# A change to a kernel

A Trainium2 kernel in Tile. Each change is traced through the code before it is run; then its result is given, and at the end why.

## The inputs

From the reference program:

~~~python
D_MODEL = 1024
BATCH = 1
SEQ = 512
DEPTH = 1
N_ATT_HEADS = 8
HEAD_DIM = 64
ATT_WIDTH = N_ATT_HEADS * HEAD_DIM
Q_BLOCK = 128
CONV_WIDTH = 512
CONV_K = 3
N_GROUPS = 4
EXPERTS_PER_GROUP = 4
N_EXPERTS = N_GROUPS * EXPERTS_PER_GROUP
TOP_K_IN_GROUP = 2
D_EXPERT = 256
PLE_DIM = 256
EPS = 1e-6
NEG_INF = -1e30
PROJ_SIZES = (ATT_WIDTH, ATT_WIDTH, ATT_WIDTH, N_ATT_HEADS,
              CONV_WIDTH, CONV_WIDTH, CONV_WIDTH, D_MODEL, D_MODEL)
PROJ_WIDTH = 3 * ATT_WIDTH + N_ATT_HEADS + 3 * CONV_WIDTH + 2 * D_MODEL
GRID_W = 64
CTX_LEN = 256
RET_HEADS = 8
RET_QK_DIM = 64
RET_V_DIM = 128
RET_QK_WIDTH = RET_HEADS * RET_QK_DIM
RET_V_WIDTH = RET_HEADS * RET_V_DIM
CHUNK = 128
ROPE_BASE = 10000.0
FOURIER_GROUPS = 4
FOURIER_GROUP_DIM = 128
FOURIER_WIDTH = FOURIER_GROUPS * FOURIER_GROUP_DIM
Q_OFF = 0
K_OFF = Q_OFF + RET_QK_WIDTH
V_OFF = K_OFF + RET_QK_WIDTH
G_OFF = V_OFF + RET_V_WIDTH
F_OFF = G_OFF + RET_V_WIDTH
IN_COLS = F_OFF + FOURIER_WIDTH
def setup_inputs(seed=0):
    out = dict(first_inputs(seed))
    for name, value in second_inputs(seed + 1).items():
        if name != "x":
            out[name + "_2"] = value
    return out
def setup_inputs(seed=0):
    import zlib
    import numpy as np
    out = dict(_drawn_inputs(seed))
    spreads = {}
    factors = {'q_norm_g': 4.123,
     'k_norm_g': 5.447,
     'b_rg': 6.3,
     'b_re': 7.76,
     'ple_norm_g': 6.836,
     'b_mod_2': 6.312,
     'norm1_w_2': 6.115,
     'b_branch_gate_2': 39.984,
     'norm2_w_2': 4.328,
     'conv_b_2': 8.0}
    for name, (base, spread) in spreads.items():
        noise = np.random.default_rng([zlib.crc32(name.encode()), seed]).standard_normal(out[name].shape)
        drawn = base * np.exp(spread * noise) if base else spread * noise
        out[name] = __import__('jax').numpy.asarray(drawn.astype(out[name].dtype))
    for name, factor in factors.items():
        out[name] = (out[name] * factor).astype(out[name].dtype)
    return out
~~~

## The kernel

This version passes the check below. Parts that the changes do not touch are left out, as marked.

~~~python
from collections import deque
from contextlib import nullcontext
from itertools import chain, islice
import numpy as np
import concourse.bass as bass
import concourse.tile as tile
from concourse import mybir
from concourse._compat import with_exitstack
F32 = mybir.dt.float32
F32R = mybir.dt.float32r
BF16 = mybir.dt.bfloat16
I32 = mybir.dt.int32
AF = mybir.ActivationFunctionType
ALU = mybir.AluOpType
AX = mybir.AxisListType
PSUM = bass.MemoryType.PSUM
DRAM = bass.MemoryType.DRAM
P = 128
S = 512
D = 1024
NT = S // P
KT = D // P
EPS = 1e-6
CAP = 96
MORE = -(-(S - CAP) // CAP)
NEG = -1e30
DEEP = 3
R_F = 0.7
R_ATT0 = 0.33
A_ATT0 = -1.6
R_ATT = 0.5 * 4
R_G1 = 0.1
R_RET = 1.5 / 4
R_FOUR = 0.37
R_G2 = 0.15
C_LATE = 1
N1 = ()
D1 = (0,)
ON3 = (1,)
ON4 = (1,)
ON5 = (1,)
def constants():
    f = np.float32
    i = np.arange(P, dtype=np.float64)
    eye = np.eye(P)
    causal = np.where(i[None, :] > i[:, None], NEG, 0.0)
    tri = (i[:, None] < i[None, :]).astype(np.float64)
    iota = np.broadcast_to(i[None, :], (P, P))
# ... lines 49 to 77 left out
MISC = {}
# ... lines 79 to 83 left out
MISC_W = _o
def weave(main, side, ratio, drain=True, acc=0.0):
    for _ in main:
        acc += ratio
        while side is not None and acc >= 1.0:
            acc -= 1.0
            next(side, 0)
        yield 1
    if side is not None and drain:
        yield from side
def interleave(main, side, ratio, drain=True, acc=0.0):
    for _ in weave(main, side, ratio, drain, acc):
        pass
def run(gen, side=None, ratio=0.0, acc=0.0):
    interleave(gen, side, ratio, False, acc)
class Feed:
    def __init__(self, deep):
        self.deep, self.todo, self.done, self.no = deep, deque(), deque(), 0
    def plan(self, jobs):
        n = len(jobs)
        self.todo.extend(zip(range(self.no, self.no + n), jobs))
        self.no += n
        return deque(range(self.no - n, self.no))
    def take(self, nos, n=1, deep=None):
        while self.todo and len(self.done) < max(n, deep or self.deep):
            i, job = self.todo.popleft()
            self.done.append((i, job()))
        res = [self.done.popleft() for _ in range(n)]
        assert [i for i, _ in res] == [nos.popleft() for _ in range(n)]
        return [r for _, r in res]
@with_exitstack
def fused_blocks(ctx, tc, a, out, probe=None, upto=99):
    nc = tc.nc
    pe, act, dve, pool, sp = nc.tensor, nc.scalar, nc.vector, nc.gpsimd, nc.sync
    if probe is None:
        probe = lambda *k: None
    cst = ctx.enter_context(tc.tile_pool(name="cst", bufs=1))
    big = ctx.enter_context(tc.tile_pool(name="big", bufs=6))
    mid = ctx.enter_context(tc.tile_pool(name="mid", bufs=5))
    unit = ctx.enter_context(tc.tile_pool(name="unit", bufs=35))
    tiny = ctx.enter_context(tc.tile_pool(name="tiny", bufs=12))
    wraw = ctx.enter_context(tc.tile_pool(name="wraw", bufs=3))
    whl = ctx.enter_context(tc.tile_pool(name="whl", bufs=4))
    psm = ctx.enter_context(tc.tile_pool(name="psm", bufs=4, space=PSUM))
    pss = ctx.enter_context(tc.tile_pool(name="pss", bufs=2, space=PSUM))
    pst = ctx.enter_context(tc.tile_pool(name="pst", bufs=2, space=PSUM))
    drm = ctx.enter_context(tc.tile_pool(name="drm", bufs=1, space=DRAM))
    def A(name, dt=F32):
        return big.tile([P, 2048], dt, tag="A", name=name)
    def T(name, dt=F32, w=1024):
        return mid.tile([P, w], dt, tag="T", name=name)
    def B(name, dt=F32, w=512):
        return unit.tile([P, w], dt, tag="B", name=name)
    def sm(name, w, dt=F32, parts=P):
        return tiny.tile([parts, w], dt, tag="s" if w <= 16 else "l", name=name)
    def pmm(name):
        return psm.tile([P, 512], F32, tag="mm", name=name)
    def psd(name):
        return pss.tile([P, 512], F32, tag="sd", name=name)
    def ptr(name):
        return pst.tile([P, 512], F32, tag="tp", name=name)
    def v3(ap, k):
        return ap.rearrange("p (k c) -> p k c", k=k)
    def bc(ap, shape):
        return ap.to_broadcast(shape)
    def split(src, hi, lo, eng=None):
        act.copy(hi, src)
        return (eng or dve).tensor_tensor(lo, src, hi.bitcast(F32), op=ALU.subtract)
    def new_hl():
        return [whl.tile([P, 1024], F32R, tag=u, name="w" + u) for u in ("hi", "lo")]
    def wsplit(src, n):
        hi, lo = new_hl()
        if len(src.shape) == 3:
            k = src.shape[1]
            split(src, v3(hi[:, :n], k), v3(lo[:, :n], k))
        else:
            split(src, hi[:, :n], lo[:, :n])
        return hi, lo
    def mm3(ps, x, y, first, last):
        pe.matmul(ps, x[0], y[0], start=first, stop=False)
        pe.matmul(ps, x[0], y[1], start=False, stop=False)
        pe.matmul(ps, x[1], y[0], start=False, stop=last)
    def wrows(w, c0, c1):
        return lambda kt, n: w[kt * P:(kt + n) * P, c0:c1].rearrange("(k p) c -> p k c", p=P)
    def new_raw(own=True):
        return wraw.tile([P, 2048], F32, tag="raw", name="raw") if own else A("raw_a")
    def tok_raw(pieces, kt, n):
        raw = new_raw()
        rv = v3(raw[:, :n * 512], n)
        for off, wd, rows in pieces:
            sp.dma_start(rv[:, :, off:off + wd], rows(kt, n))
        return raw
    feed = Feed(DEEP)
    def tok_gemm(acts, pieces, ktn, evac, nt=NT, last=0, pre=None):
# ... lines 178 to 182 left out
        raw = [pre]
        def load(i):
            kt, n, s, m = subs[i]
            if s == 0 and (i or pre is None):
                raw[0] = tok_raw(pieces, kt, n)
            return wsplit(raw[0][:, s * 512:(s + m) * 512], m * 512)
        nos = feed.plan([lambda i=i: load(i) for i in range(len(subs))])
        def steps():
            ps = [pmm("ps_tok") for _ in range(nt)]
            def mul(t, i, w):
                kt, n, s, m = subs[i]
                for j in range(m):
                    k = kt + s + j
                    mm3(ps[t], [v[:, t * P:(t + 1) * P] for v in acts[k]],
                        [v[:, j * 512:(j + 1) * 512] for v in w], k == 0, k == ktn - 1)
            for i in range(first):
                w, = feed.take(nos)
                for t in range(nt):
                    mul(t, i, w)
                    if i == len(subs) - 1:
                        evac(t, ps[t])
                    yield 1
            if last:
                ws = feed.take(nos, last)
                for t in range(nt):
                    for i, w in enumerate(ws):
                        mul(t, first + i, w)
                    evac(t, ps[t])
                    yield 1
        return steps()
    def feat_plan(pieces):
        rv = []
        def load(m):
            if m == 0:
                rv.append(v3(new_raw(), 8))
                for k0, n, off, wd, rows in pieces:
                    sp.dma_start(rv[0][:, k0:k0 + n, off:off + wd], rows(0, n))
            return [v3(u, 8) for u in wsplit(rv[0][:, :, m * P:(m + 1) * P], 1024)]
        return feed.plan([lambda m=m: load(m) for m in range(2)])
    def feat_step(nos, acts, name):
        w, = feed.take(nos)
        ps = pmm(name)
        yield from feat_mm(ps, w, acts)
        return ps
    def feat4(w, evac, acts):
        raw = [None]
        def load(i):
            q, s = divmod(i, 2)
            if s == 0:
                raw[0] = v3(new_raw(), 4)
                sp.dma_start(raw[0], wrows(w, q * 512, q * 512 + 512)(0, 4))
            return [v3(u, 4) for u in wsplit(raw[0][:, :, s * 256:(s + 1) * 256], 1024)]
        nos = feed.plan([lambda i=i: load(i) for i in range(4)])
        def steps():
            for i in range(4):
                ws, = feed.take(nos)
                for m in range(2):
                    ps = pmm("ps_f4")
                    yield from feat_mm(ps, [u[:, :, m * P:(m + 1) * P] for u in ws], acts)
                    evac(2 * i + m, ps)
        return steps()
    def keep(dst):
        def f(m, ps):
            o = B("kept")
            act.copy(o, ps)
            dst.append(o)
        return f
    def gate_merge(wcols, bias, acts, first, second, dst):
        nos = [feat_plan([(0, KT, 0, 256, wcols(i, mp * 256, mp * 256 + 256))]) for mp in range(4) for i in range(2)]
        def steps():
# ... lines 253 to 266 left out
    def feat_mm(ps, w, acts):
        n = len(acts)
        for k in range(n):
            mm3(ps, [v[:, k, :] for v in w], acts[k], k == 0, k == n - 1)
            if k % 2:
                yield 1
    misc = cst.tile([P, MISC_W], F32, name="misc")
    def C(name):
        return misc[:, MISC[name][0]:MISC[name][1]]
    ident = C("eye")
    xA = [A("x0"), A("x1")]
    xin = a["x"][0]
    def load_x(dst, t):
        sp.dma_start(dst[t // 2][:, (t % 2) * D:(t % 2 + 1) * D], xin[t * P:(t + 1) * P, :])
    def rows_of(x2):
        return [x2[t // 2][:, (t % 2) * D:(t % 2 + 1) * D] for t in range(NT)]
    def bcast_row(name, row):
        g = T(name)
        sp.dma_start(g, row.partition_broadcast(P))
        return g
    mhalf = cst.tile([P, 16], F32, name="mhalf")
    dve.memset(mhalf, -0.5)
    one = cst.tile([P, 1], F32, name="one")
    dve.memset(one, 1.0)
    first_ss = [[cst.tile([P, 1], F32, name=f"first_ss{i}{t}") for t in range(NT)] for i in range(2)]
    def rsqrt(ss, w, more=None):
        e = sm("rs_e", w)
        if more is None:
            pool.tensor_scalar(e, ss, EPS, None, op0=ALU.add)
        else:
            pool.tensor_scalar(e, ss, more, EPS, op0=ALU.add, op1=ALU.add)
        r = sm("rs_r", w)
        pool.tensor_tensor(r, e, mhalf[:, :w], op=ALU.pow)
        return r
    def sq_sum(x, ss=None):
        junk = B("junk", BF16, x.shape[-1])
        if ss is None:
            ss = sm("ss", 1)
        act.activation(junk, x, AF.Square, scale=1.0 / 32.0, accum_out=ss)
        return ss
    def first_half(which):
        return lambda t, x, ins=None: sq_sum(x[:, :D // 2], first_ss[which][t])
    def row_rstd(x, part=None):
        if part is None:
            return rsqrt(sq_sum(x), 1)
        return rsqrt(sq_sum(x[:, D // 2:]), 1, part)
    class NormT:
        def __init__(self, gain=None, keep=None, over=None, cols=None, on_act=(), on_dve=()):
            self.gain, self.cols, self.keep, self.on_act, self.on_dve = gain, cols, keep, on_act, on_dve
            if keep is not None:
                return
            if over is not None:
                self.hi, self.lo, self.acts = over.hi, over.lo, over.acts
                return
            self.hi = [A("nt_hi", F32R) for _ in range(2)]
            self.lo = [A("nt_lo", F32R) for _ in range(2)]
            self.acts = [(v3(self.hi[k // 4], 4)[:, k % 4, :], v3(self.lo[k // 4], 4)[:, k % 4, :])
                         for k in range(KT)]
        def behind(self, t, x, part, ins, then=None):
            if t:
                with tc.issue_after(ins.ins):
                    self.turn(t - 1, self.last)
                    if then is not None:
                        then(t - 1)
            self.last = self.do(t, x, part, t < NT - 1)
            if then is not None and t == NT - 1:
                then(t)
        def do(self, t, x, part=None, later=False):
            r = row_rstd(x, part)
            xs = []
            for h in range(2):
                xn = B("xn")
                c = slice(512 * h, 512 * h + 512)
                xs.append(xn)
                if self.cols is None:
# ... lines 342 to 345 left out
                else:
                    act.activation(xn, x[:, c], AF.Copy, scale=r)
                if self.keep is not None:
                    sp.dma_start(self.keep[t * P:(t + 1) * P, c], xn)
# ... lines 350 to 352 left out
        def turn(self, t, xs):
            self.tile = []
            for h, xn in enumerate(xs):
                pt = ptr("pt_n")
                for j in range(4):
                    pe.transpose(pt[:, j * P:(j + 1) * P], xn[:, j * P:(j + 1) * P], ident)
                if self.cols is not None:
                    y = B("xg")
                    for j in range(4):
                        cj = slice(j * P, j * P + P)
                        g, s = [None if u is None else u[:, 4 * h + j:4 * h + j + 1] for u in self.cols]
                        if h in self.on_act:
                            act.activation(y[:, cj], pt[:, cj], AF.Identity, scale=g, bias=0.0 if s is None else s)
                        elif s is None:
                            dve.tensor_scalar(y[:, cj], pt[:, cj], g, None, op0=ALU.mult)
# ... lines 368 to 370 left out
                if self.keep is not None:
# ... lines 372 to 374 left out
                    continue
                split(v3(pt, 4), v3(self.hi[h], 4)[:, :, t * P:(t + 1) * P],
                      v3(self.lo[h], 4)[:, :, t * P:(t + 1) * P])
    w_in = a["w_in"][0]
    w_q, w_k, w_v = ([(0, 512, wrows(w_in, c, c + 512))] for c in (0, 512, 1024))
# ... lines 380 to 391 left out
    g_attn = cst.tile([P, KT], F32, name="g_attn")
    pt = ptr("pt_g")
    pe.transpose(pt[:, :KT], grow[:8, :], ident[:8, :8])
    dve.tensor_copy(g_attn, pt[:, :KT])
    n1 = NormT(cols=(g_attn, None), on_act=N1, on_dve=D1)
    for t, x in enumerate(rows_of(xA)):
        if t == 0:
            first_half(0)(t, x)
        n1.do(t, x, first_ss[0][t] if t == 0 else None)
    hT = n1.acts
    qk = [[None] * NT, [None] * NT]
    def qk_evac(which):
        def f(t, ps):
            n, sq = B("qn"), B("sq")
            act.copy(n, ps)
            act.activation(sq, n, AF.Square, scale=0.125)
            ss = sm("qss", 8)
            s = dve.tensor_reduce(ss, v3(sq, 8), axis=AX.X, op=ALU.add)
            with tc.issue_after(s.ins):
                for scale in late:
                    scale()
            r = rsqrt(ss, 8)
            late[:] = [lambda: dve.tensor_tensor(v3(n, 8), v3(n, 8), bc(r[:, :, None], [P, 8, 64]), op=ALU.mult)]
            if t == NT - 1:
                late.pop()()
            qk[which][t] = n
        late = []
        return f
    vsp = []
    def v_evac(t, ps):
        if not vsp:
            vsp.extend((A("v_hi", F32R), A("v_lo", F32R)))
        split(ps, vsp[0][:, t * 512:(t + 1) * 512], vsp[1][:, t * 512:(t + 1) * 512])
    cq = [B("cq", F32R), B("cq", F32R)]
    ck = [B("ck", F32R), B("ck", F32R)]
    for u in cq + ck:
        act.copy(u, bc(one, [P, 512]))
    bf = cst.tile([8, 1], F32, name="bf")
    fw = B("fw", w=64)
    fwr = B("fwr", F32R, 128)
    gemm_q = tok_gemm(hT, w_q, KT, qk_evac(0), last=3, pre=raw0)
    gemm_k = tok_gemm(hT, w_k, KT, qk_evac(1), last=3)
    gemm_v = tok_gemm(hT, w_v, KT, v_evac)
    run(islice(gemm_q, 2))
    sp.dma_start(bf, a["b_f"].rearrange("o h -> h o"))
    sp.dma_start(v3(fw, KT), w_in[:, 1536:1544].rearrange("(k p) c -> p k c", p=P))
    split(fw, fwr[:, :64], fwr[:, 64:])
    rowsA = B("rowsA", w=P)
    rowsB = B("rowsB", w=P)
    dve.memset(rowsA, 0.0)
    dve.memset(rowsB, 0.0)
    cw2 = a["conv_w_2"][0].rearrange("j (m c) -> j m c", c=P)
    for j in range(2):
        sp.dma_start(rowsA[44 * j:44 * j + 44, :], cw2[j])
    sp.dma_start(rowsA[88:104, :], a["b_branch_gate_2"][0].rearrange("(m c) -> m c", c=P))
    sp.dma_start(rowsA[104:112, :], a["c_2"][0].rearrange("(m c) -> m c", c=P))
    sp.dma_start(rowsA[112:120, :], a["c_ctx_2"].rearrange("(m c) -> m c", c=P))
    for j in range(2):
        sp.dma_start(rowsA[120:121, 64 * j:64 * j + 64], a["q_norm_g"])
        sp.dma_start(rowsA[121:122, 64 * j:64 * j + 64], a["k_norm_g"])
    sp.dma_start(rowsB[0:44, :], cw2[2])
# ... lines 453 to 456 left out
    colsA = cst.tile([P, P], F32, name="colsA")
    colsB = cst.tile([P, P], F32, name="colsB")
    silu_c = cst.tile([P, 16], F32, name="silu_c")
    gq = cst.tile([P, 2], F32, name="gq")
    def columns():
        for r, c in ((rowsA, colsA), (rowsB, colsB)):
            pt = ptr("pt_c")
            pe.transpose(pt[:, :P], r, ident)
            dve.tensor_copy(c, pt[:, :P])
        dve.tensor_scalar(gq[:, 0:1], colsA[:, 120:121], 0.125, None, op0=ALU.mult)
        dve.tensor_copy(gq[:, 1:2], colsA[:, 121:122])
        yield 1
    def cw2col(j, m):
        return colsA[:, 44 * j + m:44 * j + m + 1] if j < 2 else colsB[:, m:m + 1]
    def cb2col(m):
        return colsB[:, 44 + m:45 + m]
    def cw1col(j, m):
        return colsB[:, 88 + 4 * j + m:89 + 4 * j + m]
    def bgcol(m):
        return colsA[:, 88 + m:89 + m]
# ... lines 477 to 482 left out
    rwr = cst.tile([P, 320], F32R, name="rwr")
    split(rwv, *[rwr.rearrange("p (k s c) -> p s k c", k=KT, s=2)[:, i] for i in range(2)])
    rb = cst.tile([P, 20], F32, name="rb")
    sp.dma_start(rb[:, 0:4], a["b_rg"][0].partition_broadcast(P))
    sp.dma_start(rb[:, 4:20], a["b_re"][0].partition_broadcast(P))
    identb = cst.tile([P, P], BF16, name="identb")
    dve.tensor_copy(identb, ident)
    maskb = cst.tile([P, P], BF16, name="maskb")
    dve.tensor_copy(maskb, once[:, 0:128])
    trib = cst.tile([P, P], BF16, name="trib")
    dve.tensor_copy(trib, once[:, 128:256])
    onesb = cst.tile([P, P], BF16, name="onesb")
    dve.memset(onesb, 1.0)
    tokb = cst.tile([P, NT, 2], BF16, name="tokb")
    dve.tensor_copy(tokb, C("tok").rearrange("p (t j) -> p t j", t=NT))
    pick = cst.tile([P, 4], F32R, name="pick")
    pk = sm("pk", 4)
    dve.memset(pk, 0.0)
    for n in (0, 3):
        dve.memset(pk[:, n:n + 1], 1.0)
    act.copy(pick, pk)
    dft1 = [cst.tile([P, 256], F32R, name="dft1_hi"), cst.tile([P, 256], F32R, name="dft1_lo")]
    split(once[:, 768:1024], dft1[0], dft1[1])
    ed = cst.tile([P, 16], F32, name="ed")
    eneg = cst.tile([P, 16], F32, name="eneg")
    dec = cst.tile([P, 8, 8], F32, name="dec")
    g128 = cst.tile([P, 8], F32, name="g128")
    dmat = drm.tile([P, D], F32, name="dmat")
    def decays():
# ... lines 512 to 516 left out
        for i in range(2):
            dve.tensor_tensor(dec[:, 4 * i:4 * i + 4, :], bc(pos[:, 4 * i:4 * i + 4, None], [P, 4, 8]),
                              bc(eneg[:, None, 8 * i:8 * i + 8], [P, 4, 8]), op=ALU.mult)
        act.activation(dec, dec, AF.Exp)
        for i in (0, 4):
            dve.tensor_scalar(dec[:, i, :], dec[:, i, :], 0.125, None, op0=ALU.mult)
        for i in range(2):
            r = slice(64 * i, 64 * i + 64)
            act.activation(g128[r, :], eneg[r, 8 * i:8 * i + 8], AF.Exp, scale=128.0)
        dm = [T("dm_f"), T("dm_b")]
        for i in range(2):
            for h in range(8):
                act.activation(dm[i][:, h * P:(h + 1) * P], once[:, 256 + i * P:384 + i * P], AF.Exp,
                               scale=eneg[:, 8 * i + h:8 * i + h + 1])
            dve.tensor_mul(v3(dm[i], 8), v3(dm[i], 8), bc(once[:, None, 512 + i * P:640 + i * P], [P, 8, P]))
        dve.tensor_add(dm[0], dm[0], dm[1])
        sp.dma_start(dmat, dm[0])
        yield 1
    md = drm.tile([8, D], F32, name="md")
    w_mod = a["w_mod_2"][0]
    def mod_row(acc, bias, norm, dst):
        parts = []
        for n in range(2):
            hi, lo = B("mod_hi", F32R), B("mod_lo", F32R)
            split(acc[:, n * 512:n * 512 + 512], hi, lo)
            parts.append((hi, lo))
        yield 1
        ps = ptr("ps_mod")[:2, :]
        for n in range(2):
            for i, u in enumerate(parts[n]):
                pe.matmul(ps, pick[:, 2 * n:2 * n + 2], u, start=n + i == 0, stop=n + i == 2)
        row = B("mod_row")[:2, :]
        dve.tensor_tensor(row, ps, bias, op=ALU.add)
# ... lines 550 to 552 left out
    def md_cols(name, gain, shift):
        rows = B("md_rows", w=P)
        for i, u in enumerate((gain, shift)):
            sp.dma_start(rows[8 * i:8 * i + 8, :], md[u].rearrange("(k c) -> k c", c=P))
        pt = ptr("pt_c")
        pe.transpose(pt[:, :16], rows[:16, :], ident[:16, :16])
        cols = cst.tile([P, 16], F32, name=name)
        dve.tensor_copy(cols, pt[:, :16])
        return cols[:, :8], cols[:, 8:]
    def halves_of(row):
        return row.rearrange("(q c) -> q c", q=2)
    mod_behind = None
    def mod_block(b):
# ... lines 566 to 572 left out
        for q in range(4):
            rv = v3(new_raw(), 2)
            sp.dma_start(rv, wrows(w_mod, b * D, (b + 1) * D)(2 * q, 2))
            for j in range(2):
                k = 2 * q + j
                for o, ac in zip(who, acc):
                    col = silu_c[:, o + k:o + k + 1]
                    if k == 0:
# ... lines 581 to 584 left out
            if q < 3:
                yield 1
        rows = [mod_row(acc[i], bias, norm, b + 6 * i) for i in range(len(who))]
        for _ in range(2):
            for r in rows:
                next(r, 0)
            yield 1
    hcT = []
    def ctx_norm():
        shc, gc = bcast_row("shc", md[6, :]), bcast_row("gc", md[7, :])
        rows = []
        for t in range(2):
            x = T("ctx_x")
# ... lines 598 to 600 left out
            dve.tensor_add(x, x, shc)
            rows.append(x)
        yield 1
        for kp in range(4):
            pt = ptr("pt_ctx")
            for j in range(2):
                for t in range(2):
                    pe.transpose(pt[:, j * 256 + t * P:j * 256 + (t + 1) * P],
                                 rows[t][:, (2 * kp + j) * P:(2 * kp + j + 1) * P], ident)
            h, l = B("hc_hi", F32R), B("hc_lo", F32R)
            split(pt, h, l)
# ... lines 612 to 614 left out
    def before_ctx():
        act.activation(silu_c, colsA[:, 104:120], AF.Silu)
        yield from decays()
        for b in (0, 1):
            yield from mod_block(b)
    def before_ffn():
        for b in (2, 3, 4, 5):
            yield from mod_block(b)
# ... lines 623 to 625 left out
    def kc_evac(t, ps):
        kcx.append(B("kc"))
        act.copy(kcx[t], ps)
    def kc_decay(t):
        k = kcx[t]
        for q in range(2):
            tmp = B("kdc")
            tv = v3(tmp, 4)
            for i in range(2):
                pool.tensor_tensor(tv[:, :, 64 * i:64 * i + 64], v3(k[:, q * 256:q * 256 + 256], 4),
                                   bc(dec[:, 4 * i + 2 + t, 4 * q:4 * q + 4, None], [P, 4, 64]), op=ALU.mult)
            h, l = B("kdc_hi", F32R), B("kdc_lo", F32R)
            split(tmp, h, l)
            kdc[t].append((h, l))
    def vc_evac(t, ps):
        h, l = B("vc_hi", F32R), B("vc_lo", F32R)
        split(ps, h, l)
        vcx[t].append((h, l))
    def ctx_state(q):
        ps = psd("ps_s0")
        for i in range(4):
            c = slice(i * P, i * P + P)
            for t in range(2):
                mm3(ps[:, c], [v[:, c] for v in kdc[t][q]], [v[:, c] for v in vcx[t][q]], t == 0, t == 1)
        s0 = B("s0")
        act.copy(s0, ps)
        state0.append(s0)
    def ctx_gemm(c):
        return tok_gemm(hcT, [(0, 512, wrows(w_in2, c, c + 512))], KT, kc_evac if c == 512 else vc_evac, 2)
    def forget_gate():
        psf = psd("ps_f")
        for k in range(KT):
            mm3(psf[:8, :], (fwr[:, k * 8:k * 8 + 8], fwr[:, 64 + k * 8:72 + k * 8]), hT[k], k == 0, k == KT - 1)
        z = B("z")
        dve.tensor_scalar(z[:8, :], psf[:8, :], bf, None, op0=ALU.add)
        az = B("az")
        dve.scalar_tensor_tensor(az[:8, :], z[:8, :], -1.0, z[:8, :], op0=ALU.mult, op1=ALU.max)
        act.activation(az[:8, :], az[:8, :], AF.Exp, scale=-1.0)
        act.activation(az[:8, :], az[:8, :], AF.Ln, bias=one[:8, :])
        dve.scalar_tensor_tensor(z[:8, :], z[:8, :], 0.0, az[:8, :], op0=ALU.min, op1=ALU.subtract)
        csum = B("csum")
        zero8 = B("zero8")
        dve.memset(zero8[:8, :], 0.0)
        dve.tensor_tensor_scan(csum[:8, :], z[:8, :], zero8[:8, :], 0.0, op0=ALU.add, op1=ALU.add)
        ch, cl, nh, nl = (B("c_" + s, F32R) for s in ("hi", "lo", "nhi", "nlo"))
        split(csum[:8, :], ch[:8, :], cl[:8, :])
        act.mul(nh[:8, :], ch[:8, :].bitcast(F32), -1.0)
        act.mul(nl[:8, :], cl[:8, :].bitcast(F32), -1.0)
        for i in range(2):
            for d, r, s in ((cq, 0, ch), (cq, 1, cl), (ck, 2, nh), (ck, 3, nl)):
                sp.dma_start(d[i][r:r + 97:32, :].bitcast(F32), s[4 * i:4 * i + 4, :].bitcast(F32))
        yield 1
    qkT = [[], []]
    interleave(gemm_k, chain(forget_gate(), columns()), R_F)
    def qk_turn(hp):
        for w in range(2):
            pt = ptr("pt_qk")
            for t in range(NT):
                pe.transpose(pt[:, t * P:(t + 1) * P], qk[w][t][:, hp * P:(hp + 1) * P], ident)
            h, l = B("qkT_hi", F32R), B("qkT_lo", F32R)
            act.activation(h, pt, AF.Copy, scale=gq[:, w:w + 1])
            dve.scalar_tensor_tensor(l, pt, gq[:, w:w + 1], h.bitcast(F32), op0=ALU.mult, op1=ALU.subtract)
            qkT[w].append((h, l))
    yattT = []
    probs = {}
    def scores(h, qbs=range(4)):
        hp, j = divmod(h, 2)
        rows = slice(64 * j, 64 * j + 64)
        base = slice(32 * (h % 4), 32 * (h % 4) + 4)
        cqh, ckh = cq[h // 4][base, :], ck[h // 4][base, :]
        probs.setdefault(h, [])
        for qb in qbs:
            nk = (qb + 1) * P
            ps = psd("ps_s")
            q = [v[rows, qb * P:nk] for v in qkT[0][hp]]
            k = [v[rows, :nk] for v in qkT[1][hp]]
            mm3(ps[:, :nk], q, k, True, False)
            pe.matmul(ps[:, :nk], cqh[:, qb * P:nk], ckh[:, :nk], start=False, stop=False)
            pe.matmul(ps[:, qb * P:nk], identb, maskb, start=False, stop=True)
            nm = sm("nm", 1)
            dve.tensor_reduce(nm, ps[:, :nk], axis=AX.X, op=ALU.max, negate=True)
            pr = B("pr")
            rs = sm("rs", 1)
            act.activation(pr[:, :nk], ps[:, :nk], AF.Exp, bias=nm, accum_out=rs)
            rr = sm("rr", 1)
            dve.reciprocal(rr, rs)
            dve.tensor_scalar(pr[:, :nk], pr[:, :nk], rr, None, op0=ALU.mult)
            probs[h].append(pr)
    def values(h):
        hp, j = divmod(h, 2)
        rows = slice(64 * j, 64 * j + 64)
        if j == 0:
            yattT.append((B("ya_hi", F32R), B("ya_lo", F32R)))
        yh, yl = yattT[hp]
        pn = probs.pop(h)
        src = {}
        for kbs in ((0,), (1, 3), (2,)):
            pt = ptr("pt_p")
            off = 0
            for kb in kbs:
                for qb in range(kb, 4):
                    pe.transpose(pt[:, off:off + P], pn[qb][:, kb * P:(kb + 1) * P], ident)
                    off += P
            ph, pl = B("p_hi", F32R), B("p_lo", F32R)
            split(pt[:, :off], ph[:, :off], pl[:, :off])
            off = 0
            for kb in kbs:
                w = (4 - kb) * P
                src[kb] = [u[:, off:off + w] for u in (ph, pl)]
                off += w
        yield 1
        if h < 7:
            scores(h + 1, (0, 1))
        yield 1
        ps = psd("ps_y")
        for kb in range(4):
            v = [u[:, kb * 512 + hp * P:kb * 512 + (hp + 1) * P] for u in vsp]
            mm3(ps[:, kb * P:], v, src[kb], kb == 0, kb == 3)
        split(ps[rows, :], yh[rows, :], yl[rows, :])
        yield 1
        if h < 7:
            scores(h + 1, (2, 3))
        yield 1
    def attention_start():
        for hp in range(4):
            qk_turn(hp)
            if hp == 0:
                scores(0)
            yield 1
    def attention():
        for h in range(8):
            yield from values(h)
    yconvT = []
    def conv():
        c0 = {"b": 1544, "c": 2056, "u": 2568}
        nos = {(mp, s): feat_plan([(0, KT, 0, 256, wrows(w_in, c0[s] + mp * 256, c0[s] + mp * 256 + 256))])
               for mp in range(2) for s in "cub"}
        def steps():
            for mp in range(2):
                cc, y = [], []
                for m in range(2):
                    ps = yield from feat_step(nos[mp, "c"], hT, "ps_cc")
                    cc.append(B("cc"))
                    act.copy(cc[m], ps)
                for m in range(2):
                    ps = yield from feat_step(nos[mp, "u"], hT, "ps_cu")
                    u = cc[m]
                    dve.tensor_mul(u, u, ps)
                    f = mp * 2 + m
                    yy = B("yy")
                    dve.tensor_scalar(yy, u, cw1col(2, f), None, op0=ALU.mult)
                    for jj in (1, 0):
                        d = 2 - jj
                        dve.scalar_tensor_tensor(yy[:, d:], u[:, :S - d], cw1col(jj, f), yy[:, d:],
                                                 op0=ALU.mult, op1=ALU.add)
                    y.append(yy)
                for m in range(2):
                    ps = yield from feat_step(nos[mp, "b"], hT, "ps_cb")
                    dve.tensor_mul(y[m], y[m], ps)
                    h, l = B("yc_hi", F32R), B("yc_lo", F32R)
                    split(y[m], h, l)
                    yconvT.append((h, l))
        return steps()
# ... lines 789 to 801 left out
    X = rows_of(xA)
    g_ffn = bcast_row("g_ffn", a["ffn_norm_g"][0])
    h2d = drm.tile([S, D], F32, name="h2d")
    n2 = NormT(g_ffn, keep=h2d)
    def add_evac(n, after=None):
        def f(t, ps):
            xs = X[t][:, n * 512:(n + 1) * 512]
            ins = dve.tensor_add(xs, xs, ps)
            if after is not None:
                after(t, X[t], ins)
        return f
    yd = drm.tile([16 * CAP, D], F32, name="yd")
    wg, wu, wd = a["w_gate"][0], a["w_up"][0], a["w_down"][0]
    chunk_no = [0]
    def expert_raw():
        chunk_no[0] += 1
        return new_raw((chunk_no[0] - 1) % 7 > 3)
    def w8(w):
        return w.rearrange("(p k) c -> p (k c)", k=KT)
    class Expert:
        def __init__(self, e):
            self.e, self.raw, self.parts = e, [], None
        def weights(self):
            e = self.e
            for q in range(2):
                raw = expert_raw()
                for i, w in enumerate((wg, wu)):
                    sp.dma_start(raw[:, 1024 * i:1024 * i + 1024], w8(w[e])[:, 1024 * q:1024 * q + 1024])
                self.raw.append(raw)
        def weights_early(self):
            self.parts = []
            for q in range(4):
                for w in (wg, wu):
                    self.parts.append(B("early"))
                    sp.dma_start(self.parts[-1], w8(w[self.e])[:, 512 * q:512 * q + 512])
        def split_up(self, i):
            if self.parts is None:
                return wsplit(v3(self.raw[i // 2], 2)[:, :, (i % 2) * 512:(i % 2 + 1) * 512], 1024)
            hl = new_hl()
            for j in range(2):
                split(self.parts[2 * i + j], *[u[:, 512 * j:512 * j + 512] for u in hl])
            return hl
        def weights_down(self):
            raw = expert_raw()
            sp.dma_start(v3(raw, 2), wrows(wd[self.e], 0, D)(0, 2))
            self.raw.append(raw)
        def gather(self):
            e = self.e
            self.xg = T("xg")[:CAP, :]
            pool.indirect_dma_start(out=self.xg, out_offset=None, in_=h2d[:, :],
                                    in_offset=bass.IndirectOffsetOnAxis(ap=sidx[:, e:e + 1], axis=0))
        def turn_x(self):
            xg = self.xg
            self.xs = [[B("xgT_hi", F32R), B("xgT_lo", F32R)] for _ in range(2)]
            n = 4 * CAP
            for h in range(2):
                pt = ptr("pt_x")
                for j in range(4):
                    self.turned = pe.transpose(pt[:, j * CAP:(j + 1) * CAP],
                                               xg[:, (4 * h + j) * P:(4 * h + j + 1) * P], ident[:CAP, :CAP])
                self.ready = split(pt[:, :n], *[u[:, :n] for u in self.xs[h]])
        def plan_up(self):
            self.up_nos = feed.plan([lambda i=i: self.split_up(i) for i in range(4)])
        def plan_down(self):
            self.down_nos = feed.plan([lambda i=i: wsplit(self.raw[-1][:, i * 1024:(i + 1) * 1024], 1024)
                                       for i in range(2)])
# ... lines 868 to 881 left out
        def turn(self):
            pt = ptr("pt_h")
            for j in range(2):
                pe.transpose(pt[:, j * CAP:(j + 1) * CAP], self.hid[:, j * P:(j + 1) * P], ident[:CAP, :CAP])
            self.ht = B("hidT", F32R)
            split(pt[:, :2 * CAP], self.ht[:, :2 * CAP], self.ht[:, 256:256 + 2 * CAP])
        def down(self):
            e, ht = self.e, self.ht
            w = feed.take(self.down_nos, 2)
            y = T("y")[:CAP, :]
            for n in range(2):
                ps = pmm("ps_dn")[:CAP, :]
                for k in range(2):
                    mm3(ps, [ht[:, o + k * CAP:o + (k + 1) * CAP] for o in (0, 256)],
                        [v[:, n * 512:n * 512 + 512] for v in w[k]], k == 0, k == 1)
                act.copy(y[:, n * 512:n * 512 + 512], ps)
            act.dma_start(yd[e * CAP:(e + 1) * CAP, :], y)
    gl, el = sm("gl", 16), sm("el", 64)
    glv, elv = v3(gl, NT), v3(el, NT)
    def logits(t):
        ps = psd("ps_r")
        for k in range(KT):
            h, l = n2.tile[k]
            pe.matmul(ps[:, :40], h, rwr[:, 40 * k:40 * k + 40], start=k == 0, stop=False)
            pe.matmul(ps[:, :20], l, rwr[:, 40 * k:40 * k + 20], start=False, stop=k == KT - 1)
        r = sm("rt", 20)
        dve.tensor_tensor(r, ps[:, 0:20], rb, op=ALU.add)
        dve.tensor_tensor(glv[:, t, :], r[:, 0:4], ps[:, 20:24], op=ALU.add)
        dve.tensor_tensor(elv[:, t, :], r[:, 4:20], ps[:, 24:40], op=ALU.add)
    def route(t, x, ins):
        n2.behind(t, x, first_ss[0][t], ins, logits)
# ... lines 913 to 924 left out
    def lead(v, d0):
        m = sm("ld_m", 4)
        dve.tensor_reduce(m, v, axis=AX.X, op=ALU.max)
        d = v3(sm("ld_d", 16), NT)
        dve.tensor_tensor(d, v, bc(m[:, :, None], [P, NT, 4]), op=ALU.subtract)
        q = v3(sm("ld_q", 16), NT)
        dve.scalar_tensor_tensor(q, d, 0.0, kio, op0=ALU.is_equal, op1=ALU.mult)
        f = sm("ld_f", 4)
        dve.tensor_reduce(f, q, axis=AX.X, op=ALU.max)
        o = v3(sm("ld_o", 16), NT)
        dve.tensor_tensor(o, kio, bc(f[:, :, None], [P, NT, 4]), op=ALU.is_equal)
        return m, d, o
    _, gd, og = lead(glv, None)
    ge = cst.tile([P, NT, 4], F32, name="ge")
# ... lines 939 to 948 left out
    z2 = cst.tile([P, NT], F32, name="z2")
# ... lines 950 to 966 left out
    posv = v3(posm, NT)
    def slot_tokens(e0, n, base):
        oh = T("oh", BF16, NT * n * CAP)
        ohv = oh.rearrange("p (t e s) -> p t e s", t=NT, e=n)
# ... lines 971 to 977 left out
        ps = ptr("ps_ix")
# ... lines 979 to 985 left out
    sidx = cst.tile([CAP, 16], I32, name="sidx")
    def slots(e0, n):
        return dve.tensor_copy(sidx[:, e0:e0 + n], slot_tokens(e0, n, 0))
    begun = slots(0, 1)
    with tc.issue_after(begun.ins):
# ... lines 991 to 996 left out
        mosti = cst.tile([P, 1], I32, name="mosti")
# ... lines 998 to 1002 left out
        raw = []
        def load(k):
            if k == 0:
                raw.append(new_raw())
                sp.dma_start(v3(raw[0], 2), wrows(a["w_ple"][0], 0, D)(0, 2))
            return wsplit(raw[0][:, k * 1024:(k + 1) * 1024], 1024)
        nos = feed.plan([lambda k=k: load(k) for k in range(2)])
        def steps():
            w = feed.take(nos, 2)
            for n in range(2):
                for t in range(NT):
                    ps = pmm("ps_ple")
                    for k in range(2):
                        mm3(ps, [v[:, t * P:(t + 1) * P] for v in pT[k]],
                            [v[:, n * 512:n * 512 + 512] for v in w[k]], k == 0, k == 1)
                    ple[t, n] = B("ple")
                    act.copy(ple[t, n], ps)
                    yield 1
        return steps()
    def ple_turn(pv):
        for k in range(2):
            pt = ptr("pt_ple")
            for t in range(NT):
                pe.transpose(pt[:, t * P:(t + 1) * P], pv[:, t, k * P:(k + 1) * P], ident)
            h, l = B("pT_hi", F32R), B("pT_lo", F32R)
            split(pt, h, l)
            pT.append((h, l))
# ... lines 1030 to 1043 left out
    for e in range(16):
# ... lines 1045 to 1064 left out
        if e == 7:
            with tc.issue_after(ex[7].ready.ins):
# ... lines 1067 to 1074 left out
                gates = cst.tile([P, 2, NT], F32, name="gates")
                dve.tensor_mul(gates[:, 0, :], gv, rden)
                dve.tensor_mul(gates[:, 1, :], gates[:, 0, :], z2)
                trow = cst.tile([P, 2, NT], I32, name="trow")
                frow = cst.tile([P, 2, NT], I32, name="frow")
                fgate = cst.tile([P, 2, NT], F32, name="fgate")
# ... lines 1081 to 1107 left out
    yf = drm.tile([16 * MORE * CAP, D], F32, name="yf")
    fid = drm.tile([16 * MORE, CAP], I32, name="fid")
# ... lines 1110 to 1172 left out
    def rows_at(r0):
        return lambda w, c0, c1: lambda kt, n: w[r0 + kt * P:r0 + (kt + n) * P, c0:c1].rearrange(
            "(k p) c -> p k c", p=P)
# ... lines 1176 to 1201 left out
        def steps():
            yield from qkv_steps
            for m in range(2):
                ps = yield from feat_step(gate_nos, h4, "ps_g")
                sg.append(B("sg2"))
                act.activation(sg[m], ps, AF.Silu)
        return steps()
    found = {}
    def fetch(t, i):
        found[t, i] = T("yg")
        pool.indirect_dma_start(out=found[t, i], out_offset=None, in_=yd[:, :],
                                in_offset=bass.IndirectOffsetOnAxis(ap=trow[:, i, t:t + 1], axis=0))
    def combine(t):
        for i in range(2):
            dve.scalar_tensor_tensor(X[t], found[t, i], gates[:, i, t:t + 1], X[t], op0=ALU.mult, op1=ALU.add)
        n3.do(t, X[t])
# ... lines 1218 to 1233 left out
    def pg_evac_of(n):
        def f(t, ps):
            sg = B("sg")
            act.activation(sg, ps, AF.Sigmoid)
            dve.tensor_mul(sg, sg, ple[t, n])
            xs = X[t][:, n * 512:(n + 1) * 512]
            ins = dve.tensor_add(xs, xs, sg)
            if n == 1:
                n4.behind(t, X[t], first_ss[1][t], ins)
            else:
                first_half(1)(t, X[t])
        return f
# ... lines 1246 to 1257 left out
        def rv(i, hh):
            return qkv[:, :, i * P + hh * 64:i * P + hh * 64 + 64]
        qkT = []
# ... lines 1261 to 1274 left out
    def ret_cores():
# ... lines 1276 to 1286 left out
        for o in o_heads:
# ... lines 1288 to 1290 left out
            yield 1
    def ret_head(hd, hh, rv, qkT, v, sg, dmh):
        tq, tk = B("tq"), B("tk")
        for tt, i in ((tq, 0), (tk, 1)):
# ... lines 1295 to 1301 left out
        pt = ptr("pt_qd")
# ... lines 1303 to 1308 left out
        ps = psd("ps_sc")
# ... lines 1310 to 1316 left out
        ps = psd("ps_kv")
# ... lines 1318 to 1339 left out
        ps = [psd("ps_o") for _ in range(2)]
# ... lines 1341 to 1349 left out
        on = B("on")
# ... lines 1351 to 1369 left out
        pt = ptr("pt_o")
# ... lines 1371 to 1378 left out
        raw = []
        def load(i):
            if i == 0:
                raw.append(new_raw())
                sp.dma_start(v3(raw[0], 4), a["k_dft2"].rearrange("(k p) c -> p k c", p=P))
            return wsplit(raw[0][:, i * 1024:(i + 1) * 1024], 1024)
# ... lines 1385 to 1387 left out
            def project():
                f = len(fT)
                ps = yield from feat_step(nos[f // 2], h4, "ps_f2")
                h, l = B("fT_hi", F32R), B("fT_lo", F32R)
                split(ps, h, l)
                fT.append((h, l))
# ... lines 1394 to 1433 left out
    def ret_out():
        nos = [feat_plan([(0, KT, 0, 256, wrows(a["w_ret_out_2"][0], mp * 256, mp * 256 + 256))]) for mp in range(4)]
        def steps():
            for m in range(8):
                ps = yield from feat_step(nos[m // 2], oT, "ps_ro")
                keep(o_ret)(m, ps)
        return steps()
# ... lines 1441 to 1450 left out
    def gated_evac(n, gate, after=None):
        def f(t, ps):
            y = B("gy")
            c = slice(n * 512, n * 512 + 512)
            dve.tensor_mul(y, ps, gate[:, c])
            ins = dve.tensor_add(X[t][:, c], X[t][:, c], y)
            if after is not None:
                after(t, X[t], ins)
        return f
# ... lines 1460 to 1469 left out
    HB = 11
    def ffn_up(m, hidT, toks=(slice(0, S),)):
        nos = feat_plan([(0, KT, 0, P, wrows(w_up, m * P, m * P + P)),
                         (0, KT, P, P, wrows(w_up, 2816 + m * P, 2944 + m * P))])
# ... lines 1474 to 1500 left out
    def finish(t, x, ins):
# ... lines 1502 to 1509 left out
        r = row_rstd(x, first_ss[1][t])
        def scale():
            for h in range(2):
                c = slice(512 * h, 512 * h + 512)
                if t < NT - 1:
                    dve.scalar_tensor_tensor(o[:, c], x[:, c], r, gfin[:, c], op0=ALU.mult, op1=ALU.mult)
                elif h:
                    dve.tensor_scalar(o[:, c], o[:, c], r, None, op0=ALU.mult)
                else:
                    act.activation(o[:, c], o[:, c], AF.Copy, scale=r)
                sp.dma_start(out[0, t * P:(t + 1) * P, c], o[:, c])
# ... lines 1521 to 1545 left out
_INS = ['x', 'p', 'attn_norm_g', 'w_in', 'b_f', 'q_norm_g', 'k_norm_g', 'conv_w', 'w_out_att',
# ... lines 1547 to 1551 left out
_OUTS = [((1, 512, 1024), 'float32')]
def kernel(**inputs):
# ... lines 1554 to 1562 left out
    for name, v in host.items():
        arrays[f"in_{name}_dram"] = v
        args[name] = nc.dram_tensor(f"in_{name}_dram", v.shape, _mybir.dt.from_np(v.dtype), kind="ExternalInput").ap()
    shape, dtype = _OUTS[0]
    out = nc.dram_tensor("out_0_dram", shape, _mybir.dt.from_np(_np.dtype(dtype)), kind="ExternalOutput").ap()
# ... lines 1568 to 1572 left out
~~~

## The check

Each version is built for the chip and then run in the instruction-level simulator with its race detector on. The run must end, and the outputs must be finite and agree with the reference within bounds. A version can fail by a data race, a semaphore race, a deadlock, NaN or inf, wrong values, a read of memory that it has not written, or a refusal by the build. The simulator fills memory that was never written with NaN and refuses most reads of bytes that still belong to an earlier tile. Tile gives a tile its slot at its first write; tiles of one tag take their slots in the order in which the code first writes them, while other ready work may be reordered; a deadlock over slots is found when the kernel is built.

## Change 1, to the kernel above

~~~diff
--- before.py
+++ after.py
@@ -21,7 +21,7 @@
 NT = S // P
 KT = D // P
 EPS = 1e-6
-CAP = 96
+CAP = 64
 MORE = -(-(S - CAP) // CAP)
 NEG = -1e30
 DEEP = 3
@@ -119,7 +119,7 @@
         probe = lambda *k: None
     cst = ctx.enter_context(tc.tile_pool(name="cst", bufs=1))
     big = ctx.enter_context(tc.tile_pool(name="big", bufs=6))
-    mid = ctx.enter_context(tc.tile_pool(name="mid", bufs=5))
+    mid = ctx.enter_context(tc.tile_pool(name="mid", bufs=4))
     unit = ctx.enter_context(tc.tile_pool(name="unit", bufs=35))
     tiny = ctx.enter_context(tc.tile_pool(name="tiny", bufs=12))
     wraw = ctx.enter_context(tc.tile_pool(name="wraw", bufs=3))
~~~

### Trace

1. The diff has two hunks.
   - `CAP` goes from 96 to 64. This touches `MORE`, `yd`, `yf`, `fid`, `sidx`, `oh`, `xg`, `xgT`, `hidT`, `y` and the expert transposes and matmuls.
   - `mid` goes from 5 to 4 buffers. This touches tag "T" only: `shc`, `gc`, `ctx_x`, `dm_f`, `dm_b`, `g_ffn`, `oh`, `xg`, `y`, `yg` and any T tile in left-out lines.

2. Derived sizes. Before, `MORE` was ceil(416/96) = 5; now it is ceil(448/64) = 7. Coverage is 64 + 7·64 = 512, exactly S, so even an expert that takes every token has slots. `yd` has 1024 rows and `yf` has 16·7·64 = 7168 rows against 7680 before. `fid` is [112, 64]. If 16·MORE becomes a partition count, 112 is within 128.

3. Do more tokens overflow, and is that handled? 512 tokens with two experts each give 1024 assignments, a mean of 64 per expert, so some experts pass 64 unless the load is exactly even. The printed lines keep an overflow path: `mosti`, `yf`, `fid`, `frow` and `fgate` exist, and `MORE` is derived from `CAP`. The lines that fill them are left out and are not guessed at. No printed line holds a literal 96 or 5 tied to the capacity.

4. Expert transposes in `turn_x`: `xg` is [64, 1024], and each input is `xg[:, 128 columns]` with `ident[:64, :64]`. The output is `pt[:, j*64:(j+1)*64]`, at columns 0, 64, 128 and 192, ending at 256 of a 512-column bank. Then `n = 4 * CAP` = 256, and `split(pt[:, :n], ...)` reads exactly the written columns.

5. `turn` writes `pt[:, 0:64]` and `pt[:, 64:128]`. The split fills `ht[:, :128]` and `ht[:, 256:384]`. `down` reads `o + k*64` for o in (0, 256): [0,64), [64,128), [256,320), [320,384). All were written, and the unwritten gap 128..255 is not read.

6. `down` output: `ps` is [64, 512] fp32, one bank and two quadrants. The first matmul has start on, the later ones accumulate on the same 64 partitions, and the copy reads the same 64. The Trainium skill says `has_written` is per 32-partition quadrant; 64 fills two quadrants exactly, so no inactive partition is left. `y` goes to `yd[e*64:(e+1)*64, :]`; e = 0 gives 0..63, e = 7 gives 448..511, and e = 15 gives 960..1023, the end of `yd`.

7. Gather: `sidx` is [64, 16] and `xg` is `[:CAP, :]`, so offsets and rows match. `oh` needs 4·n·64 BF16 columns, fewer than before for each n. The inner lines of `slot_tokens` are left out.

8. Space: `mid` loses one slot of at least 4 KiB. `xgT` and `hidT` stay in 2 KiB slots. Any cst table scaled by `MORE` grows by small amounts. No pressure arises.

9. Do four T slots deadlock? Known joint needs:
   - `decays` requests `dm_f` and `dm_b`, two, dead after the `dmat` DMA.
   - `ctx_norm` holds `shc`, `gc` and two `ctx_x` that `rows.append(x)` keeps to the transposes: four, exactly the pool. The printed attention stream allocates only tags B, tp, sd and small ones. `g_ffn` is created later in the text; the exact place where `ctx_norm` runs is left out.
   - The router holds `g_ffn` and then `oh`.

10. Experts: `xg` is freed by the transposes in `turn_x`, and `y` by its store to `yd`. Neither holds the other, so a fifth first write only delays. For `combine`, each call reads two `yg`; even with all eight fetches written ahead, `yg` number 5 waits for `combine(0)`, which needs tiles 1 and 2 only. `combine` itself allocates no T tile on a printed line.

11. Could reuse of a slot one tile earlier race? Tile releases a slot after all accessors of the old tile and orders the next first write behind that. All printed T accesses go through tile objects. The accumulators in `mod_block` and the outputs in `finish` are partly left out, so their tag and count stay open, but no printed line shows a fifth T tile needed together with four others.

12. Weighing: no printed line fails. The riskiest place is `ctx_norm` with exactly four held T tiles, where an unseen fifth would give a slot deadlock at the build. The line that closes it on the printed text is `rows.append(x)` over `range(2)` with `shc` and `gc`, total four. Next comes the overflow path, now used more; `MORE` covers 512 exactly. The forecast is a pass, with a slot deadlock as the main remaining doubt.

Verdict before the run: it passes the check (chance of passing: 71 in 100).

### Result

The version deadlocked.

~~~text
DeadlockException: Deadlock detected!
Tile ctx_x_3196 (needed by I-3197, InstDMACopy from kernel.py::598) is waiting for a slot of tag 'T' of pool 'mid' (bufs=4); all of that tag's slots are held by ctx_x_3185, g_ffn_3131, gc_3183, shc_3181.
Tile raw_a_4110 (needed by I-4111, InstDMACopy from kernel.py::829) is waiting for a slot of tag 'A' of pool 'big' (bufs=6); all of that tag's slots are held by raw_a_3331, raw_a_3334, raw_a_3337, raw_a_3340, xr0_3125, xr1_3126.
Tile pt_ctx_3261 (needed by I-3262, InstMatmult from kernel.py::608) is waiting for a slot of tag 'tp' of pool 'pst' (bufs=2); all of that tag's slots are held by pt_ctx_3243, pt_ctx_3252.
Tile whi_3889 (needed by I-3891, InstTensorCopy from kernel.py::150) is waiting for a slot of tag 'hi' of pool 'whl' (bufs=4); all of that tag's slots are held by whi_3845, whi_3849, whi_3855, whi_3871.
Tile raw_4105 (needed by I-4106, InstDMACopy from kernel.py::846) is waiting for a slot of tag 'raw' (without tag= or offset=, a tile's tag is its name) of pool 'wraw' (bufs=3); all of that tag's slots are held by raw_3887, raw_3925, raw_3929.
If the tiles on a line above must be live at the same time, raise bufs= for their tag or give some of them another tag.
  line 1568, in kernel: with _tile.TileContext(nc) as tc:
~~~

## Trying a fix

The first line of the message has `ctx_x_3196` waiting for tag T while `ctx_x_3185`, `g_ffn_3131`, `gc_3183` and `shc_3181` hold all four slots of `mid`. Step 9 counted four tiles for `ctx_norm` and left `g_ffn` outside that count. `g_ffn`, numbered first, still holds its slot as the gain of `n2`. `shc` and `gc` must last to the second `ctx_x`, and `rows.append(x)` keeps the first one for the transposes, so five tiles are live together. The stalls on `pt_ctx`, `whi`, `raw` and `raw_a` likely follow. Cutting `mid` from 5 to 4 set this off; `CAP` sizes none of the five. The repair can supply a fifth slot. Moving `g_ffn` to `cst` would cost the same 4 KiB permanently, so restoring the buffer suits better.

~~~diff
--- before.py
+++ after.py
@@ -120,5 +120,5 @@
     cst = ctx.enter_context(tc.tile_pool(name="cst", bufs=1))
     big = ctx.enter_context(tc.tile_pool(name="big", bufs=6))
-    mid = ctx.enter_context(tc.tile_pool(name="mid", bufs=4))
+    mid = ctx.enter_context(tc.tile_pool(name="mid", bufs=5))
     unit = ctx.enter_context(tc.tile_pool(name="unit", bufs=35))
     tiny = ctx.enter_context(tc.tile_pool(name="tiny", bufs=12))
~~~

Five slots hold `g_ffn`, `shc`, `gc` and both `ctx_x`, as in the passing kernel, so the transposes can run and release them. `CAP` stays 64. The pool regains 4 KiB per partition, which fitted before; tables scaled by `MORE` may have grown slightly. The main doubt is the left-out overflow code, now with seven rounds of 64 slots, which the deadlock kept from running. A pass is likelier than not. Chance of passing: 77 in 100.

The patched version was refused by the build.

~~~text
ValueError: Not enough space for pool "whl" with 32 kb per partition, max_allocated=0 in MemoryType.SB. There was 30.9375 kb per partition left
  Pool allocated at kernel.py:126
  line 1569, in kernel: fused_blocks(tc, args, out)
~~~

### A second try, on top of the first

The first try's count of five live T tiles stands, but its patch fell short: five buffers do not fit. `whl` needs 32 KiB per partition and finds 30.9375, a shortfall of 1.0625, so step 8 and the first forecast misjudged space. Something outside `mid` likely grew with `MORE`, from 5 to 7, in left-out lines. Four buffers give back 4 KiB and leave 34.9375, so the cut belongs with the new `CAP`, and the five must become at most four. Tag A can carry `ctx_x`: when the first run stuck, `big` held only `xr0`, `xr1` and four `raw_a` numbered from 3331, above `ctx_x_3196`. Those four slots were therefore obtainable without `ctx_norm` ending. Both `ctx_x` tiles can use them first and release them after their transposes.

~~~diff
--- before.py
+++ after.py
@@ -120,5 +120,5 @@
     cst = ctx.enter_context(tc.tile_pool(name="cst", bufs=1))
     big = ctx.enter_context(tc.tile_pool(name="big", bufs=6))
-    mid = ctx.enter_context(tc.tile_pool(name="mid", bufs=5))
+    mid = ctx.enter_context(tc.tile_pool(name="mid", bufs=4))
     unit = ctx.enter_context(tc.tile_pool(name="unit", bufs=35))
     tiny = ctx.enter_context(tc.tile_pool(name="tiny", bufs=12))
@@ -595,5 +595,5 @@
         rows = []
         for t in range(2):
-            x = T("ctx_x")
+            x = A("ctx_x")[:, :D]
             sp.dma_start(x, a["ctx_2"][0, t * P:(t + 1) * P, :])
             r = row_rstd(x)
~~~

`ctx_norm` then holds `shc` and `gc` beside `g_ffn`, three T slots of four. The `ctx_x` views keep 1024 columns and take two A slots ahead of the `raw_a` tiles, which then wait only for the context transposes. SBUF returns to the total that the deadlocked build had already allocated. The remaining risk is a later place, in left-out lines, that needs five T tiles, or a fault in the overflow rounds. That weighs heavily but less than even. Chance of passing: 66 in 100.

The patched version passed the check.

The pass bears out the slot count: the patch cures the fault for the check (not run on a chip) and keeps both hunks. It gives up two A slots of 2048 columns, half used, during `ctx_norm`. The second try's "step 8 … misjudged space" is false: step 8 judged four buffers, and that layout was allocated, with at least 2.9375 KiB to spare, as a T slot takes at least 4 KiB. Its link from `MORE` to the growth is a guess at left-out lines, marked likely.

## Why change 1 failed

Two rules decide the case. Tiles of one tag that are live together may not exceed `bufs`; the deadlock report states it, and the fifth buffer of `mid` kept it before the change.

All SBUF pools that are open together must also fit in a partition, as the first try's refusal shows. With `CAP` 96 five buffers fitted; with `CAP` 64 they did not, so the pools other than `whl` take at least 1.0625 KiB more than before.

On a chip. The build stops while the instructions are being ordered, so no program exists and nothing reaches a chip.

The trace in hindsight. Step 9 went wrong. It counted "four, exactly the pool", then listed "The router holds `g_ffn` and then `oh`" as a separate period. That the two periods do not overlap was assumed, never checked.

The printed code gave a warning. `g_ffn` is requested where `n2` is built and handed to it as its gain. `ctx_norm` is a generator, so its place in the text says nothing of when its tiles are first written. With any outside T tile live across it, four slots are too few.

Step 12 named the right place and the right failure class, but looked for "an unseen fifth", while `g_ffn` was printed and named in step 9. The line that it says closes the doubt, `rows.append(x)`, does not, because the total of four there leaves out `g_ffn`. Where `ctx_norm` runs is not printed, so step 11 is right that no printed line shows the five needed together; the deadlock report shows it. The capacity arithmetic in steps 2 to 6 holds.

Step 8's space verdict held for four buffers alone. The first try carried over the old kernel's fit without a new sum; the patched version leaves `mid` at four and moves two tiles instead.

To carry over. When `bufs` of a shared tag is lowered, add to the tiles a function or generator holds together every long-lived tile of that tag requested elsewhere, such as a gain row, and treat it as live unless a line shows that its last use comes earlier or its first write later. Before giving the buffer back, check that the pools still fit with the rest of the change in place.
